# A change to a kernel

A Trainium2 kernel in raw Bass. Each change is traced through the code before it is run; then its result is given, and at the end why.

## The inputs

From the reference program:

~~~python
D_MODEL = 2048
BATCH = 1
SEQ = 256
DEPTH = 2
DEC_BATCH = 8
DEC_SEQ = 4
PAST_LEN = 1024
PAGE_SIZE = 128
D_A = D_MODEL // 2
A_GROUPS = 8
A_CHUNK = 128
B_HEADS = 8
B_HEAD_DIM = (D_MODEL // 2) // B_HEADS
D_B = B_HEADS * B_HEAD_DIM
MOBA_BLOCK = 256
MOBA_TOPK = 3
Q_BLOCK = 128
D_C = D_MODEL
CONV_W = 31
N_AB = (DEPTH + 1) // 2
N_CONV = DEPTH // 2
EPS = 1e-6
NEG = -1e30
kernel_name = 'hybrid_chunkmlp_moba_conformer_decode_step'
_drawn_inputs = setup_inputs
def setup_inputs(seed: int = 0) -> dict:
    key = jax.random.key(seed)
    ks = jax.random.split(key, 32)
    f = jnp.float32
    n_pages = PAST_LEN // PAGE_SIZE
    n_phys = (DEC_BATCH * n_pages * 5) // 4
    nrm = lambda k, s, sc: jax.random.normal(k, s, f) * sc
    d_ab_in = 3 * D_A + 4 * D_B
    perm = jax.random.permutation(ks[5], n_phys)[:DEC_BATCH * n_pages]
    return {
        'x_prompt': nrm(ks[0], (BATCH, SEQ, D_MODEL), 1.0),
        'x_sample': nrm(ks[1], (DEC_BATCH, DEC_SEQ, D_MODEL), 1.0),
        'cache_b_k': nrm(ks[2], (N_AB, n_phys, PAGE_SIZE, B_HEADS, B_HEAD_DIM), 1.0),
        'cache_b_v': nrm(ks[3], (N_AB, n_phys, PAGE_SIZE, B_HEADS, B_HEAD_DIM), 1.0),
        'state_c_conv': nrm(ks[4], (N_CONV, DEC_BATCH, CONV_W - 1, D_C), 0.5),
        'page_table': perm.reshape(DEC_BATCH, n_pages).astype(jnp.int32),
        'c_prompt': nrm(ks[6], (BATCH, D_MODEL), 1.0),
        'c_sample': nrm(ks[7], (DEC_BATCH, D_MODEL), 1.0),
        'ada_w': nrm(ks[8], (DEPTH, D_MODEL, 3 * D_MODEL), 0.5 * D_MODEL ** -0.5),
        'ada_b': nrm(ks[9], (DEPTH, 3 * D_MODEL), 0.01),
        'norm_g': 1.0 + nrm(ks[10], (DEPTH, D_MODEL), 0.05),
        'ab_w_in': nrm(ks[11], (N_AB, D_MODEL, d_ab_in), D_MODEL ** -0.5),
        'a_ln_g': 1.0 + nrm(ks[12], (N_AB, D_A), 0.05),
        'a_ln_b': nrm(ks[13], (N_AB, D_A), 0.05),
        'a_ws': nrm(ks[14], (N_AB, A_GROUPS, A_CHUNK, A_CHUNK), A_CHUNK ** -0.5),
        'a_bs': 1.0 + nrm(ks[15], (N_AB, A_GROUPS, A_CHUNK), 0.1),
        'ab_w_out': nrm(ks[16], (N_AB, D_A + D_B, D_MODEL), (D_A + D_B) ** -0.5),
        'c_w_in': nrm(ks[17], (N_CONV, D_MODEL, 3 * D_C), D_MODEL ** -0.5),
        'c_conv_w': nrm(ks[18], (N_CONV, CONV_W, D_C), CONV_W ** -0.5),
        'c_conv_b': nrm(ks[19], (N_CONV, D_C), 0.01),
        'c_ln_g': 1.0 + nrm(ks[20], (N_CONV, D_C), 0.05),
        'c_ln_b': nrm(ks[21], (N_CONV, D_C), 0.05),
        'c_w_out': nrm(ks[22], (N_CONV, D_C, D_MODEL), D_C ** -0.5),
        'final_norm_g': 1.0 + nrm(ks[23], (D_MODEL,), 0.05),
    }
def setup_inputs(seed=0):
    import zlib
    import numpy as np
    out = dict(_drawn_inputs(seed))
    spreads = {}
    factors = {'ada_b': 3.653, 'a_bs': 5.728, 'c_conv_b': 8.0, 'c_ln_g': 8.0, 'c_ln_b': 8.0}
    for name, (base, spread) in spreads.items():
        noise = np.random.default_rng([zlib.crc32(name.encode()), seed]).standard_normal(out[name].shape)
        drawn = base * np.exp(spread * noise) if base else spread * noise
        out[name] = __import__('jax').numpy.asarray(drawn.astype(out[name].dtype))
    for name, factor in factors.items():
        out[name] = (out[name] * factor).astype(out[name].dtype)
    return out
~~~

## The kernel

This version passes the check below. Parts that the changes do not touch are left out, as marked.

~~~python
from contextlib import ExitStack
import concourse.bass as bass
from concourse import mybir
F32 = mybir.dt.float32
F32R = mybir.dt.float32r
I32 = mybir.dt.int32
ACT = mybir.ActivationFunctionType
ALU = mybir.AluOpType
AX = mybir.AxisListType
P = 128
D = 2048
KC = D // P
SEQ = 256
NS, DS = 8, 4
SR0 = SEQ
R = SEQ + NS * DS
HEADS, HD = 8, 128
DA = 1024
GC = DA // P
# ... lines 20 to 24 left out
HALO = CW - 1
NC9 = 1 + NS
EPS = 1e-6
# ... lines 28 to 30 left out
PAIRS_QKV, PAIRS_REST, PAIRS_OUT, PAIRS_AB, PAIRS_Z = 12, 16, 8, 16, 8
P_QKV = 0
P_REST = P_QKV + PAIRS_QKV
P_OUT0 = P_REST + PAIRS_REST
P_AB = P_OUT0 + PAIRS_OUT
P_Z = P_AB + PAIRS_AB
P_OUT1 = P_Z + PAIRS_Z
X_QKV = 8
X_K = X_QKV + 6
X_REST = X_K + 8
X_OUT0 = X_REST + 12
X_AB = X_OUT0 + 2
A_QKV, A_REST, A_OUT0, A_AB = 8, 14, 18, 20
TAPROWS = 72
EXPOS = HALO + DS
def trunk(nc, x_prompt, x_sample, cache_k, cache_v, state_conv, page_table, c_prompt, c_sample, ada_w, ada_b,
# ... lines 47 to 65 left out
    with ExitStack() as ctx:
        def sb(name, shape, dt=F32):
            return ctx.enter_context(nc.sbuf_tensor(name, shape, dt))
        def sem(name):
            return ctx.enter_context(nc.semaphore(name))
        XT = sb("XT", [P, KC, R])
        HH = sb("HH", [P, KC, R], F32R)
        HL = sb("HL", [P, KC, R], F32R)
        NACT = 56 * R
        ACTS = sb("ACTS", [P, NACT])
        WRAW = sb("WRAW", [P, 4, 4, 256])
        WHI = sb("WHI", [P, 4, 4, 256], F32R)
        WLO = sb("WLO", [P, 4, 4, 256], F32R)
        XR = sb("XR", [P, 4, 2048])
        CT = sb("CT", [P, KC, 32])
        ADA = sb("ADA", [P, 48, NC9])
        VT = sb("VT", [P, 208])
        IDENT = sb("IDENT", [P, P])
# ... lines 84 to 89 stand in the diff
        RB = SCR[:, 0:R]
        SQ = [SCR[:, R:2 * R], SCR[:, 2 * R:3 * R]]
        ADAS = SCR[:, R:R + 512]
        PTAB = SCR[0:1, R + 512:R + 576].bitcast(I32)
        RZ = SCR[:, 0:2]
# ... lines 95 to 97 left out
        V_FIN = VT[:, 96:112]
        V_ADAB = VT[:, 112:208]
        def A(lo, n, parts=P):
            return ACTS[0:parts, lo:lo + n]
        def chunks(first, n):
            return A(first * R, n * R).rearrange("p (c r) -> p c r", r=R)
        Q, K, V = chunks(0, 8), chunks(8, 8), chunks(16, 8)
# ... lines 105 to 109 left out
        HOFF = KC * (SEQ + HALO + NS * EXPOS)
        HF = A(HOFF, KC * R).rearrange("p (c r) -> p c r", r=R)
        o = 24 * R
        KROW = [A(o, DA), A(o + 1024, DA), A(o + 2048, DA, 32)]
        VROW = [A(o + 3072, DA), A(o + 4096, DA)]
        PMASK = A(o + 5120, 384)
        PP = [A(o + 5504, 384), A(o + 5888, 384)]
        PPT = [A(o + 6272, 384), A(o + 6656, 384)]
# ... lines 118 to 145 left out
        GP = SEQ + HALO + NS * EXPOS
        GLU = A(0, KC * GP).rearrange("p (c n) -> p c n", n=GP)
        Y = HF
        STROW = [A(HOFF, D, 120), A(HOFF + D, D, 120)]
        EX = A(HOFF + KC * R, EXPOS * TAPROWS).rearrange("p (o l) -> p o l", l=TAPROWS)
        Z = XR[:].rearrange("p a n -> p (a n)")[:, 0:KC * R].rearrange("p (c r) -> p c r", r=R)
        YROW = [A(HOFF, D), A(HOFF + D, D), A(HOFF + 2 * D, D, 32)]
# ... lines 153 to 156 left out
        s_ident = sem("identity_built")
# ... lines 158 to 160 left out
        s_pmx, s_kv, s_res, s_res2, ada_part = (sem("pa_max"), sem("kv_stored"), sem("residual_added"),
# ... lines 162 to 165 left out
        cl_rdy, ln_mean, ln_y, ln_r, ln_s, ln_z, f_cpa, f_cpd, s_fin = (sem(n) for n in (
# ... lines 167 to 169 left out
        w_hi, w_lo, w_used = sem("w_hi"), sem("w_lo"), sem("w_used")
        acc_free = sem("acc_free")
        x_rdy = [sem(f"x_rdy{c}") for c in range(4)]
        x_used = sem("x_used")
        ada_cp, ada_tr, ada_done = sem("ada_copied"), sem("ada_turned"), sem("ada_done")
        s_sq, s_sqmm = sem("squares_ready"), sem("squares_summed")
        s_hf, s_hh, s_hl = sem("rows_normalised"), sem("input_hi"), sem("input_lo")
        s_act, s_dve, s_pool = sem("act_chain"), sem("dve_chain"), sem("pool_chain")
        s_stat, s_root = sem("statistic_ready"), sem("root_ready")
# ... lines 179 to 190 left out
        pts_rdy = sem("probs_staged")
        o_row, o_tr, o_cp = sem("o_row"), sem("o_turned"), sem("o_copied")
        g_ws, g_wst, g_wsc, g_act, g_vt, g_mix, g_bs = (sem("ws_masked"), sem("ws_turned"), sem("ws_copied"),
            sem("gate_acts"), sem("va_turned"), sem("mixed"), sem("bs_loaded"))
        st_ld, st_tr, st_cp = sem("state_loaded"), sem("state_turned"), sem("state_copied")
# ... lines 196 to 201 stand in the diff
        OUTS = [0]
        chain_n = {"act": 0, "dve": 0, "pool": 0}
        chain_sem = {"act": s_act, "dve": s_dve, "pool": s_pool}
        def link(eng, who, ins):
            chain_n[who] += 1
            ins.then_inc(chain_sem[who], 1)
            eng.wait_ge(chain_sem[who], chain_n[who])
        def bc(ap, shape):
            return ap.to_broadcast(shape)
        def part(ap):
            return ap.rearrange("p c (s i) -> p c s i", i=DS)
        def store(eng, dst, src):
            eng.dma_start(dst, src).then_inc(s_out, 16)
            OUTS[0] += 1
        def load_w(sp, p, c, w_v, col, first=False, turn=0):
# ... lines 217 to 220 left out
        def load_pair(sp, p, w_v, col, first=False, turn=0):
            for c in range(4):
                load_w(sp, p, c, w_v, col, first, turn)
        def split_hi(act, p, c, first=False):
            act.wait_ge(w_raw[c], 16 * p + 16)
            if not first:
                act.wait_ge(w_used, 4 * (p - 1) + c + 1)
            act.activation(WHI[:, c], WRAW[:, c], ACT.Copy).then_inc(w_hi, 1)
        def split_lo(eng, p, c):
            eng.wait_ge(w_hi, 4 * p + c + 1)
            eng.tensor_tensor(WLO[:, c], WRAW[:, c], WHI[:, c].bitcast(F32), ALU.subtract).then_inc(w_lo, 1)
        def split_hi4(act, p, first=False):
            for c in range(4):
                split_hi(act, p, c, first)
        def split_lo4(eng, p):
            for c in range(4):
                split_lo(eng, p, c)
        def products(pe, p, parity, inputs, first=False, turn=0):
            if not first:
                pe.wait_ge(acc_free, p - 1)
            for c in range(4):
                pe.wait_ge(w_lo, 4 * p + c + 1)
                pe.wait_ge(s_hl, inputs + 4 * c + 4)
                for kk in range(4):
                    k = 4 * ((c + turn) % 4) + kk
                    for n in range(2):
                        out = PS[:, ACC[2 * parity + n], 0:R]
                        whi, wlo = WHI[:, c, kk, n * P:(n + 1) * P], WLO[:, c, kk, n * P:(n + 1) * P]
                        s, e = c == 0 and kk == 0, c == 3 and kk == 3
                        pe.matmul(out, whi, HH[:, k, :], start=s, stop=False)
                        pe.matmul(out, whi, HL[:, k, :], start=False, stop=False)
                        last = pe.matmul(out, wlo, HH[:, k, :], start=False, stop=e)
                last.then_inc(w_used, 1)
        def copy_out(dve, p, parity, n):
            dve.wait_ge(w_used, 4 * p + 4)
            dst = A(n * R, 2 * R) if isinstance(n, int) else ACTS[:, bass.ds(n * R, 2 * R)]
            dve.tensor_copy(dst.rearrange("p (c r) -> p c r", r=R),
                            PS[:, 2 * parity:2 * parity + 2, 0:R]).then_inc(acc_free, 1)
        def add_gated(dve, p, parity, n, seq):
            dve.wait_ge(w_used, 4 * p + 4)
# ... lines 261 to 278 stand in the diff
                    sp.wait_ge(x_used, 4 * (quad - 1) + c + 1)
                for half in range(2):
                    k = 4 * c + 2 * half
                    sp.dma_start(XR[:, c, half * 1024:(half + 1) * 1024].rearrange("p (k n) -> p k n", k=2),
# ... lines 283 to 292 left out
        def ada_copy(act, quad, a, first=False):
            act.wait_ge(x_used, 4 * quad + 4)
            if not first:
                act.wait_ge(ada_tr, a)
            act.activation(ADAS, PS[:, M0, :], ACT.Copy).then_inc(ada_cp, 1)
        def ada_turn(pe, a, first=False):
# ... lines 299 to 303 left out
            last.then_inc(ada_tr, 1)
        def ada_reduce(dve, a, b, layer):
            dve.wait_ge(ada_tr, a + 1)
            dst = ADA[:, bass.ds(4 * b, 4), :]
            src = PS[:, M1, :].rearrange("p (m j r) -> p m r j", m=4, j=4)[:, :, 0:NC9, :]
            dve.tensor_reduce(dst, src, AX.X, ALU.add).then_inc(ada_part, 1)
            dve.wait_ge(ada_part, a + 1)
            bias = V_ADAB[:, bass.ds(48 * layer + 4 * b, 4)]
            dve.tensor_tensor(dst, dst, bc(bias.unsqueeze(2), [P, 4, NC9]), ALU.add).then_inc(ada_done, 1)
        def scale_times_gain(dve, layer):
            sc = ADA[:, 16:32, :]
            link(dve, "dve", dve.tensor_scalar(sc, sc, 1.0, None, ALU.add))
            link(dve, "dve", dve.tensor_tensor(sc, sc, bc(V_NORM[:, 16 * layer:16 * layer + 16].unsqueeze(2), [P, 16, NC9]), ALU.mult))
        def squares(act, src, n, base):
            for k in range(n):
                if base + k >= 2:
                    act.wait_ge(s_sqmm, base + k - 1)
                act.activation(SQ[k % 2], src[:, k, :], ACT.Square).then_inc(s_sq, 1)
        def sum_squares(pe, n, base, bank):
            for k in range(n):
                pe.wait_ge(s_sq, base + k + 1)
                pe.matmul(PS[:, bank, 0:R], ONES[:], SQ[k % 2], start=k == 0, stop=k == n - 1).then_inc(s_sqmm, 1)
        def variance_inverse(dve, base, bank, width, stat):
            dve.wait_ge(s_sqmm, base)
            link(dve, "dve", dve.tensor_scalar(RB, PS[:, bank, 0:R], 1.0 / width, EPS, ALU.mult, ALU.add))
            dve.reciprocal(RB, RB).then_inc(s_stat, 1)
        def root(act, n):
            act.wait_ge(s_stat, n)
            act.activation(RB, RB, ACT.Sqrt).then_inc(s_root, 1)
        def normalise(dve, n, base):
            dve.wait_ge(s_root, n)
            xs, hs = part(XT[:, :, SR0:R]), part(HF[:, :, SR0:R])
            link(dve, "dve", dve.tensor_tensor(HF[:, :, SR0:R], XT[:, :, SR0:R],
                                               bc(RB[:, SR0:R].unsqueeze(1), [P, KC, NS * DS]), ALU.mult))
            link(dve, "dve", dve.tensor_tensor(hs, hs, bc(ADA[:, 16:32, 1:NC9].unsqueeze(3), [P, KC, NS, DS]), ALU.mult))
            link(dve, "dve", dve.tensor_tensor(hs, hs, bc(ADA[:, 0:16, 1:NC9].unsqueeze(3), [P, KC, NS, DS]), ALU.add))
            for k in range(KC + 2):
                if k < KC:
                    dve.tensor_tensor(HF[:, k, 0:SEQ], XT[:, k, 0:SEQ], RB[:, 0:SEQ], ALU.mult).then_inc(s_hf, 1)
                if k >= 2:
                    lo_part(dve, HF, k - 2, k - 2, base + k - 2)
        def lo_part(dve, src, k, dst, count):
            dve.wait_ge(s_hh, count + 1)
            dve.tensor_tensor(HL[:, dst, :], src[:, k, :], HH[:, dst, :].bitcast(F32), ALU.subtract).then_inc(s_hl, 1)
        def modulate(act, hf_base, used):
            if used:
                act.wait_ge(w_used, used)
            for k in range(KC):
                act.wait_ge(s_hf, hf_base + k + 1)
                link(act, "act", act.activation(HF[:, k, 0:SEQ], HF[:, k, 0:SEQ], ACT.Identity,
                                                bias=ADA[:, k, 0:1], scale=ADA[:, 16 + k, 0:1]))
                act.activation(HH[:, k, :], HF[:, k, :], ACT.Copy).then_inc(s_hh, 1)
        def start_act(act):
            act.wait_ge(s_cz, 1)
            act.dma_start(CROW[0:1, :], c_prompt).then_inc(s_crow, 16)
            act.dma_start(CROW[1:NC9, :], c_sample).then_inc(s_crow, 16)
# ... lines 360 to 363 left out
            for t, rows in ((norm_g.rearrange("l (k p) -> (l k) p", p=P), 32),
# ... lines 365 to 370 left out
                act.dma_start(VROWS1[at:at + rows, :], t).then_inc(s_vec, 16)
# ... lines 372 to 379 left out
            with act.Fori(4, 6) as a:
                ada_copy(act, a, a)
            act.wait_ge(ada_tr, 6)
            act.wait_ge(s_setup_cp, 4 + KC)
            squares(act, XT, KC, 0)
            act.wait_ge(s_sqmm, KC)
            act.dma_start(PTAB, page_table.rearrange("(a s) t -> a (s t)", a=1)).then_inc(s_ptab, 16)
            with act.Fori(6, 8) as a:
                ada_copy(act, a, a)
            root(act, 1)
# ... lines 390 to 396 stand in the diff
            last.then_inc(s_setup_pe, 1)
            pe.wait_ge(s_vec, 9 * 16)
            pe.transpose(PS[:, M2, 0:112], VROWS1, IDENT[0:112, 0:112])
            pe.transpose(PS[:, M2, 112:208], VROWS2, IDENT[0:96, 0:96]).then_inc(s_setup_pe, 1)
            pe.wait_ge(s_setup_cp, 1)
            for k in range(KC):
                last = pe.transpose(PS[:, M3, k * CW:(k + 1) * CW], CWROW[:, k * P:(k + 1) * P], IDENT[0:CW, 0:CW])
            last.then_inc(s_setup_pe, 1)
            pe.wait_ge(s_consts, 1)
            pe.transpose(PS[:, ACC[3], 0:P], ROWSEED, IDENT[:]).then_inc(s_setup_pe, 1)
# ... lines 407 to 428 left out
        def start_dve(dve):
            dve.wait_ge(s_setup_pe, 1)
            dve.tensor_copy(CT[:], PS[:, M3, :].rearrange("p (k c) -> p k c", c=32)).then_inc(s_setup_cp, 1)
            dve.wait_ge(s_setup_pe, 2)
            dve.tensor_copy(VT[:], PS[:, M2, 0:208]).then_inc(s_setup_cp, 1)
            dve.wait_ge(s_setup_pe, 3)
            dve.tensor_copy(CWT[:], PS[:, M3, 0:KC * CW].rearrange("p (k c) -> p k c", c=CW)).then_inc(s_setup_cp, 1)
# ... lines 436 to 449 left out
            for k in range(KC):
                dve.wait_ge(s_setup_pe, 5 + k)
                dve.tensor_copy(XT[:, k, :], PS[:, ACC[k % 4], 0:R]).then_inc(s_setup_cp, 1)
            with dve.Fori(4, 6) as a:
                ada_reduce(dve, a, a, 0)
            variance_inverse(dve, KC, M3, D, 1)
            with dve.Fori(6, 8) as a:
                ada_reduce(dve, a, a, 0)
            dve.wait_ge(ada_done, 8)
            scale_times_gain(dve, 0)
            split_lo4(dve, 0)
            normalise(dve, 1, 0)
        def start_pool(pool):
            pool.memset(CROW, 0.0).then_inc(s_cz, 1)
            link(pool, "pool", pool.memset(IDENT[:], 0.0))
# ... lines 465 to 470 stand in the diff
                      allow_small_or_imprecise_dtypes=True)
            for h in range(HEADS):
                last = pool.memset(seed[32:33, :, h, :], SLOPES[h])
            link(pool, "pool", last)
            pool.sem_inc(s_consts, 1)
            pool.iota(BIAS, [[1, PAST]], base=-PAST, channel_multiplier=0, allow_small_or_imprecise_dtypes=True)
            pool.iota(IOTA4, [[0, NS], [1, DS]], base=0, channel_multiplier=0, allow_small_or_imprecise_dtypes=True)
            link(pool, "pool", pool.memset(OMASK, 0.0))
# ... lines 479 to 483 left out
            pool.sem_inc(s_consts, 1)
# ... lines 485 to 509 left out
        def qkv_dve(dve):
# ... lines 511 to 520 left out
            dve.wait_ge(acc_free, 12)
            dve.tensor_scalar(Q, Q, QSCALE, None, ALU.mult).then_inc(s_qs, 1)
        ROW_FILLS = ([(K, rt, half) for rt in range(3) for half in range(2)]
                     + [(V, rt, half) for rt in range(2) for half in range(2)])
        def rows_pe(pe):
            pe.wait_ge(acc_free, 12)
            for f, (t, rt, half) in enumerate(ROW_FILLS):
                if f >= 4:
                    pe.wait_ge((s_rowc, s_rowc2)[f % 2], (f - 4) // 2 + 1)
                rows = P if rt < 2 else NS * DS
# ... lines 531 to 538 left out
        def row_copy(eng, f):
            t, rt, half = ROW_FILLS[f]
            rows = P if rt < 2 else NS * DS
            dst = (KROW if f < 6 else VROW)[rt][:, half * 512:(half + 1) * 512]
# ... lines 543 to 563 left out
        def prompt_pe(pe):
# ... lines 565 to 568 left out
            for h in range(HEADS + 2):
                if h < HEADS:
                    if h >= 2:
                        pe.wait_ge(s_pb, h - 1)
                    bank = ACC[h % 2]
# ... lines 574 to 584 left out
                if 0 <= g < HEADS:
# ... lines 586 to 588 left out
                    bank, pt = (M2, M3)[g % 2], PPT[g % 2]
# ... lines 590 to 686 left out
        def kphase_act(act):
# ... lines 688 to 692 left out
            for b in range(2):
                with act.Fori(0, 4) as tp:
                    for j in range(4):
                        for hh in (0, 2):
                            dst = kt_wait(act, 4 * b + tp, j, hh)
# ... lines 698 to 705 left out
        def kphase_dve(dve):
# ... lines 707 to 722 left out
            for b in range(2):
                with dve.Fori(0, 4) as tp:
                    q = 4 * b + tp
                    for j in range(4):
                        for hh in (1, 3):
                            dst = kt_wait(dve, q, j, hh)
# ... lines 729 to 811 left out
        def o_place(dve, b):
            dve.wait_ge(o_tr, b + 1)
            for h in range(HEADS):
                src = PS[:, M2 + h // 4, (h % 4) * P:(h % 4 + 1) * P].rearrange("p (j g q) -> p j g q", j=4, g=HEADS)[:, :, h, :]
                dst = Q[:, h, SR0 + 16 * b:SR0 + 16 * b + 16].rearrange("p (j q) -> p j q", j=4)
# ... lines 817 to 847 left out
        MIXS = A(24 * R + 2048, 256).rearrange("p (g s t) -> p g s t", g=GC, s=NS)
        MIXT = A(16 * R + 2048, 256).rearrange("p (g s t) -> p g s t", g=GC, s=NS)
# ... lines 850 to 915 left out
        def gmlp_dve(dve):
            dve.wait_ge(g_mean, 1)
            link(dve, "dve", dve.tensor_scalar(RB, PS[:, M0, 0:R], 1.0 / DA, None, ALU.mult))
            dve.tensor_tensor(VA, VA, bc(RB.unsqueeze(1), [P, GC, R]), ALU.subtract).then_inc(g_ln, 1)
            dve.wait_ge(g_act, 3)
            dve.wait_ge(o_cp, 2)
            dve.tensor_tensor(Q, Q, ZB, ALU.mult).then_inc(g_yb, 1)
# ... lines 923 to 925 left out
            dve.wait_ge(s_root, 2)
            link(dve, "dve", dve.tensor_tensor(VA, VA, bc(RB.unsqueeze(1), [P, GC, R]), ALU.mult))
            for k in range(GC):
                dve.tensor_scalar(VA[:, k, :], VA[:, k, :], V_ALNG[:, k:k + 1], V_ALNB[:, k:k + 1], ALU.mult, ALU.add).then_inc(g_vn, 1)
            dve.wait_ge(g_wst, 1)
            dve.tensor_copy(WST, PS[:, M2:M3 + 1, :].rearrange("p a (g t) -> p (a g) t", t=P)).then_inc(g_wsc, 1)
            for x in range(2):
                dve.wait_ge(g_vt, 2 * x + 2)
                dve.tensor_copy(VAROW[:, x, 512:1024], PS[:, ACC[2 * x + 1], :]).then_inc(g_vcd, 1)
            dve.wait_ge(g_vt, 5)
            dve.tensor_copy(AVROW[:, 512:1024], PS[0:NS * DS, M3, :]).then_inc(g_av, 1)
# ... lines 937 to 940 left out
            for s in range(DS):
                n = DS - s
                w = W4.rearrange("p (g t s) -> p g t s", g=GC, t=DS)[:, :, s:, s].unsqueeze(2)
                dst = MIXS if s == 0 else MIXT
# ... lines 945 to 958 left out
            dve.tensor_tensor(VA, VA, ZA, ALU.mult).then_inc(g_ya, 1)
            for k in range(GC):
                lo_part(dve, VA, k, k, KC + GC + k)
        def out0_pe(pe):
            pe.wait_ge(g_mr, GC)
            with pe.Fori(0, 2) as i:
                p = P_OUT0 + 4 * i
                ada_sum_block(pe, X_OUT0 + i, A_OUT0 + i)
                products(pe, p, 0, KC, turn=2)
                products(pe, p + 1, 1, KC, turn=2)
# ... lines 969 to 995 stand in the diff
            pool.wait_ge(s_kv, 16 * 6)
            pool.memset(GLU[:, :, 0:HALO], 0.0).then_inc(s_zero, 1)
            for t in range(2):
                pool.dma_start(STROW[t], state_conv[0, 4 * t:4 * t + 4].rearrange("s w d -> (s w) d")).then_inc(st_ld, 16)
            store(pool, conv_sample[0, :, 0:HALO - DS, :], state_conv[0, :, DS:HALO, :])
        def state_pe(pe):
            pe.wait_ge(st_ld, 32)
            for f in range(8):
                t, g = f // 4, f % 4
                bank = (M2, M3)[f % 2]
                if f >= 2:
                    pe.wait_ge(st_cp, f - 1)
                for x in range(4):
                    last = pe.transpose(PS[:, bank, x * 120:(x + 1) * 120], STROW[t][:, (4 * g + x) * P:(4 * g + x + 1) * P],
                                        IDENT[0:120, 0:120])
                last.then_inc(st_tr, 1)
        def state_act(act):
            for f in range(8):
                t, g = f // 4, f % 4
                act.wait_ge(st_tr, f + 1)
                dst = GLU[:, 4 * g:4 * g + 4, SEQ + HALO:GP].rearrange("p c (s o) -> p c s o", o=EXPOS)
# ... lines 1017 to 1034 stand in the diff
            dve.tensor_copy(GLU[:, bass.ds(m, 2), HALO:HALO + SEQ], PS[:, 0:2, 0:SEQ])
            dst = GLU[:, bass.ds(m, 2), SEQ + HALO:GP].rearrange("p c (s o) -> p c s o", o=EXPOS)[:, :, :, HALO:EXPOS]
            dve.tensor_copy(dst, part(PS[:, 0:2, SR0:R])).then_inc(acc_free, 1)
        def glu_gate(dve, d):
            m = 2 * d
            dve.wait_ge(acc_free, P_AB + 2 * d + 2)
            sig = Y[:, bass.ds(m, 2), :]
            g = GLU[:, bass.ds(m, 2), HALO:HALO + SEQ]
            dve.tensor_tensor(g, g, sig[:, :, 0:SEQ], ALU.mult)
            g = GLU[:, bass.ds(m, 2), SEQ + HALO:GP].rearrange("p c (s o) -> p c s o", o=EXPOS)[:, :, :, HALO:EXPOS]
            dve.tensor_tensor(g, g, part(sig[:, :, SR0:R]), ALU.mult).then_inc(s_glu, 1)
        def sigmoid_b(act, d):
            act.wait_ge(w_used, 4 * (P_AB + 2 * d + 1) + 4)
            act.wait_ge(acc_free, P_AB + 2 * d + 1)
            act.activation(Y[:, bass.ds(2 * d, 2), :], PS[:, 2:4, 0:R], ACT.Sigmoid).then_inc(acc_free, 1)
        def spread(act, m, piece, first=False):
# ... lines 1051 to 1055 left out
            src = bass.AP(tensor=gp.tensor, offset=gp.offset, ap=[gp.ap[0], [1, hi - lo], [4, 64]])
            act.activation(EX[:, lo:hi, 0:64], src, ACT.Copy)
            srcs = g[:, SEQ + HALO:GP].rearrange("p (s o) -> p o s", o=EXPOS)[:, lo:hi, :]
            act.activation(EX[:, lo:hi, 64:TAPROWS], srcs, ACT.Copy).then_inc(s_ex, 1)
        TAPN = CW + 1
        def taps(dve, m, w0, w1):
            y = Y[:, bass.ds(m, 1), :].rearrange("p c r -> p (c r)")
            n0 = TAPN * m
            for w in range(w0, w1):
# ... lines 1065 to 1068 left out
                src = EX[:, w:w + DS, :].rearrange("p o l -> p (o l)")
                tap = CWT[:, bass.ds(m, 1), w:w + 1].rearrange("p a b -> p (a b)")
                dst = y if w % 2 == 0 else RB
# ... lines 1072 to 1077 left out
                else:
                    ins = dve.scalar_tensor_tensor(dst, src, tap, dst, ALU.mult, ALU.add)
                ins.then_inc(s_tap, 1)
            if w1 == CW:
                dve.wait_ge(s_tap, n0 + CW)
                dve.tensor_tensor(y, y, RB, ALU.add).then_inc(s_tap, 1)
# ... lines 1084 to 1095 left out
        def spread_part(act, m, p, s, last=False):
# ... lines 1097 to 1166 left out
        def z_act(act):
            for i in range(2):
                for s in range(4):
                    p = P_Z + 4 * i + s
                    act.wait_ge(w_used, 4 * p + 4)
                    n = 2 * (p - P_Z)
                    act.activation(Z[:, n:n + 2, :], PS[:, 2 * (s % 2):2 * (s % 2) + 2, 0:R], ACT.Silu).then_inc(acc_free, 1)
# ... lines 1174 to 1182 left out
        def cln_pool(pool):
            pool.wait_ge(s_tap, TAPN * KC)
            pool.tensor_copy(CL[:, :, 0:HALO], GLU[:, :, SEQ:SEQ + HALO])
            src = GLU[:, :, SEQ + HALO:GP].rearrange("p c (s o) -> p c s o", o=EXPOS)[:, :, :, HALO:EXPOS]
            pool.tensor_copy(CL[:, :, HALO:62].rearrange("p c (s i) -> p c s i", i=DS), src).then_inc(cl_rdy, 1)
        def cln_pe(pe):
            for k in range(KC):
                pe.wait_ge(s_tap, TAPN * (k + 1))
                last = pe.matmul(PS[:, M0, 0:R], ONES[:], Y[:, k, :], start=k == 0, stop=k == KC - 1)
            last.then_inc(ln_mean, 1)
            pe.wait_ge(cl_rdy, 1)
            pe.wait_ge(acc_free, P_OUT1)
# ... lines 1195 to 1208 stand in the diff
            for k in range(KC + 4):
                if k < KC:
                    dve.tensor_tensor(Y[:, k, :], Y[:, k, :], RB, ALU.mult).then_inc(ln_r, 1)
                if 2 <= k < KC + 2:
                    dve.wait_ge(ln_s, k - 1)
                    dve.tensor_tensor(YN[:, k - 2, :].rearrange("p (l i) -> p l i", i=DS),
                                      Y[:, k - 2, :].rearrange("p (i l) -> p l i", i=DS),
                                      Z[:, k - 2, :].rearrange("p (l i) -> p l i", i=DS), ALU.mult).then_inc(ln_z, 1)
# ... lines 1217 to 1223 stand in the diff
                    act.wait_ge(s_sqmm, base + k - 1)
                act.activation(SQ[k % 2], Y[:, k, :], ACT.Square).then_inc(s_sq, 1)
            root(act, 4)
            act.wait_ge(w_used, 4 * P_OUT1)
            for k in range(KC + 2):
                if k < KC:
                    act.wait_ge(ln_r, k + 1)
                    act.activation(Y[:, k, :], Y[:, k, :], ACT.Silu, bias=V_CLNB[:, k:k + 1], scale=V_CLNG[:, k:k + 1]).then_inc(ln_s, 1)
                if k >= 2:
                    act.wait_ge(ln_z, k - 1)
# ... lines 1234 to 1279 stand in the diff
            pool.wait_ge(cp_cp, 1)
            store(pool, conv_prompt[0, 0], CPROW[0:HALO])
            for s in range(NS):
                store(pool, conv_sample[0, s, HALO - DS:HALO, :], CPROW[HALO + DS * s:HALO + DS * s + DS])
        def rest_col(n):
            return 256 * (24 + n if n < 4 else n - 4)
        @block.sync
        def _(sp):
# ... lines 1288 to 1319 left out
            for i in range(8):
                load_pair(sp, P_OUT0 + i, wout_v, 256 * i, turn=2)
                if i in (1, 5):
                    load_ada(sp, X_OUT0 + 1 + i // 4, 1, 512 * (7 + i // 4))
            for i in range(4):
                for s in range(4):
                    d = 2 * i + s // 2
                    load_pair(sp, P_AB + 4 * i + s, cin_v, 256 * d + D * (s % 2))
                if i < 3:
                    load_ada(sp, X_AB + i + 1, 1, 512 * (9 + i))
            with sp.Fori(0, 8) as i:
# ... lines 1331 to 1344 stand in the diff
        def _(pe):
            start_pe(pe)
            qkv_pe(pe)
            rows_pe(pe)
            prompt_pe(pe)
            kphase_pe(pe)
            rest_pe(pe)
# ... lines 1352 to 1358 stand in the diff
            out1_pe(pe)
        @block.scalar
        def _(act):
            start_act(act)
# ... lines 1363 to 1424 left out
~~~

## The check

Each version is built for the chip and then run in the instruction-level simulator with its race detector on. The run must end, and the outputs must be finite and agree with the reference within bounds. A version can fail by a data race, a semaphore race, a deadlock, NaN or inf, wrong values, a read of memory that it has not written, or a refusal by the build. The simulator fills memory that was never written with NaN and refuses most reads of bytes that still belong to an earlier tile.

## Change 1, to the kernel above

~~~diff
--- before.py
+++ after.py
@@ -84,6 +84,7 @@
         ONES = sb("ONES", [P, P])
         SCR = sb("SCR", [P, 3 * R])
         CWT = sb("CWT", [P, KC, CW])
+        RT = sb("RT", [P, 4])
         PS = ctx.enter_context(nc.psum_tensor("PS", [P, 8, 512], F32))
         ACC = [0, 1, 2, 3]
         M0, M1, M2, M3 = 4, 5, 6, 7
@@ -196,6 +197,9 @@
         s_glu, s_ex, s_tap = sem("glu_ready"), sem("taps_spread"), sem("taps_done")
         cp_tr, cp_cp = sem("conv_rows_turned"), sem("conv_rows_copied")
         f_tr, f_row = sem("final_turned"), sem("final_scaled")
+        n1_sq, n1_add, n1_sum, n1_mod = sem("x1_squares"), sem("x1_squares_added"), sem("x1_squares_summed"), sem("x1_modulated")
+        n2_sq, n2_add, n2_sum = sem("x2_squares"), sem("x2_squares_added"), sem("x2_squares_summed")
+        f_end0, f_end1 = sem("y_by_dve"), sem("y_by_act")
         s_out = sem("outputs_stored")
         s_zero = sem("halo_zeroed")
         block = ctx.enter_context(nc.Block())
@@ -261,18 +265,18 @@
             if seq is not None:
                 dve.wait_ge(s_res, seq)
             gate = ADA[:, bass.ds(32 + n, 2), :]
-            tmp = RB[:, 0:64].rearrange("p (c s i) -> p c s i", c=2, i=DS)
             acc = PS[:, 2 * parity:2 * parity + 2, SR0:R]
-            dve.tensor_tensor(tmp, part(acc), bc(gate[:, :, 1:NC9].unsqueeze(3), [P, 2, NS, DS]),
+            dve.tensor_tensor(part(acc), part(acc), bc(gate[:, :, 1:NC9].unsqueeze(3), [P, 2, NS, DS]),
                               ALU.mult).then_inc(s_res2, 1)
             for x in range(2):
                 xt = XT[:, bass.ds(n + x, 1), 0:SEQ].rearrange("p c r -> p (c r)")
                 g0 = ADA[:, bass.ds(32 + n + x, 1), 0:1].rearrange("p a b -> p (a b)")
-                last = dve.scalar_tensor_tensor(xt, PS[:, 2 * parity + x, 0:SEQ], g0, xt, ALU.mult, ALU.add)
-            last.then_inc(acc_free, 1)
+                dve.scalar_tensor_tensor(xt, PS[:, 2 * parity + x, 0:SEQ], g0, xt, ALU.mult, ALU.add)
             dve.wait_ge(s_res2, (0 if seq is None else seq) + 1)
             xs = XT[:, bass.ds(n, 2), SR0:R]
-            dve.tensor_tensor(xs, xs, tmp.rearrange("p c s i -> p c (s i)"), ALU.add).then_inc(s_res, 1)
+            dve.tensor_tensor(xs, acc, xs, ALU.add).then_inc(s_res, 1)
+            dve.wait_ge(s_res, (0 if seq is None else seq) + 1)
+            dve.sem_inc(acc_free, 1)
         def load_ada(sp, quad, layer, col, first=False):
             for c in range(4):
                 if not first:
@@ -390,7 +394,7 @@
             split_hi4(act, 0, first=True)
             modulate(act, 0, 0)
         def start_pe(pe):
-            pe.wait_ge(s_ident, 2)
+            pe.wait_ge(s_ident, 3)
             pe.wait_ge(s_silu, 1)
             for k in range(KC):
                 last = pe.transpose(PS[:, M3, k * 32:(k + 1) * 32], CROW[:, k * P:(k + 1) * P], IDENT[0:32, 0:32])
@@ -465,6 +469,7 @@
             pool.affine_select(out=IDENT[:], in_=IDENT[:], compare_op=ALU.not_equal, fill=1.0, base=0,
                                pattern=[[-1, P]], channel_multiplier=1).then_inc(s_ident, 1)
             pool.memset(ONES[:], 1.0).then_inc(s_ident, 1)
+            pool.memset(RT[:], 1.0).then_inc(s_ident, 1)
             link(pool, "pool", pool.memset(ROWSEED, 0.0))
             seed = ROWSEED.rearrange("p (j h q) -> p j h q", j=4, h=HEADS)
             pool.iota(ROWSEED[0:1, :], [[0, 4], [0, HEADS], [1, DS]], base=0, channel_multiplier=0,
@@ -969,27 +974,41 @@
                 ada_turn(pe, A_OUT0 + i)
                 products(pe, p + 2, 0, KC, turn=2)
                 products(pe, p + 3, 1, KC, turn=2)
+        SQ2 = [A(13536 + 2 * R * x, 2 * R).rearrange("p (c r) -> p c r", r=R) for x in range(3)]
+        S2 = A(13536 + 6 * R, 2 * R).rearrange("p (c r) -> p c r", r=R)
+        def pair_square(act, x):
+            act.wait_ge(s_res, x + 1)
+            if x >= 3:
+                act.wait_ge(n1_add, x - 2)
+            act.activation(SQ2[x % 3], XT[:, 2 * x:2 * x + 2, :], ACT.Square).then_inc(n1_sq, 1)
+        def pair_add(dve, x):
+            dve.wait_ge(n1_sq, x + 1)
+            if x == 0:
+                dve.tensor_copy(S2, SQ2[0]).then_inc(n1_add, 1)
+            else:
+                dve.wait_ge(n1_add, x)
+                dve.tensor_tensor(S2, S2, SQ2[x % 3], ALU.add).then_inc(n1_add, 1)
         def out0_act(act):
-            for i in range(2):
-                p = P_OUT0 + 4 * i
-                if i:
-                    split_hi4(act, p)
-                ada_copy(act, X_OUT0 + i, A_OUT0 + i)
-                split_hi4(act, p + 1)
-                split_hi4(act, p + 2)
-                split_hi4(act, p + 3)
+            for x in range(8):
+                if x:
+                    split_hi4(act, P_OUT0 + x)
+                if x in (0, 4):
+                    ada_copy(act, X_OUT0 + x // 4, A_OUT0 + x // 4)
+                if x >= 2:
+                    pair_square(act, x - 2)
         def out0_dve(dve):
-            for i in range(4):
-                p = P_OUT0 + 2 * i
-                if i:
+            for x in range(8):
+                p = P_OUT0 + x
+                if x:
                     split_lo4(dve, p)
-                    add_gated(dve, p - 1, 1, 4 * i - 2, 2 * i - 1)
-                if i in (1, 3):
-                    ada_reduce(dve, A_OUT0 + i // 2, 6 + i // 2, 1)
-                split_lo4(dve, p + 1)
-                add_gated(dve, p, 0, 4 * i, 2 * i if i else None)
+                    add_gated(dve, p - 1, (x - 1) % 2, 2 * x - 2, x - 1 if x > 1 else None)
+                if x in (2, 6):
+                    ada_reduce(dve, A_OUT0 + x // 4, 6 + x // 4, 1)
+                if x >= 3:
+                    pair_add(dve, x - 3)
             add_gated(dve, P_AB - 1, 1, 14, 7)
-            scale_times_gain(dve, 1)
+            for x in range(5, 8):
+                pair_add(dve, x)
         def state_pool(pool):
             pool.wait_ge(s_hl, 2 * KC)
             pool.wait_ge(g_avst, 16)
@@ -1017,18 +1036,51 @@
                 act.activation(dst[:, :, 4 * t:4 * t + 4, 0:HALO],
                                PS[:, (M2, M3)[f % 2], 0:480].rearrange("p (c s w) -> p c s w", c=4, w=HALO),
                                ACT.Copy).then_inc(st_cp, 1)
+        def norm1_pe(pe):
+            pe.wait_ge(n1_add, 8)
+            pe.wait_ge(st_cp, 8)
+            for x in range(2):
+                last = pe.matmul(PS[:, M3, 0:R], ONES[:], S2[:, x, :], start=x == 0, stop=x == 1)
+            last.then_inc(n1_sum, 1)
         def norm1_act(act):
+            pair_square(act, 6)
+            pair_square(act, 7)
+            act.activation(RT[:, 3:4], RT[:, 3:4], ACT.Sqrt)
             split_hi4(act, P_AB)
-            act.wait_ge(s_res, 8)
-            act.wait_ge(ada_tr, A_AB)
-            squares(act, XT, KC, KC + GC)
-            act.wait_ge(s_sqmm, 2 * KC + GC)
             root(act, 3)
-            modulate(act, KC, 4 * P_AB)
+            act.wait_ge(w_used, 4 * P_AB)
+            for k in range(KC):
+                if k % 2 == 0:
+                    act.wait_ge(s_hf, KC + k // 4 + 1)
+                    link(act, "act", act.activation(HF[:, k, 0:SEQ], HF[:, k, 0:SEQ], ACT.Identity,
+                                                    bias=ADA[:, k, 0:1], scale=ADA[:, 16 + k, 0:1]))
+                else:
+                    act.wait_ge(n1_mod, k // 2 + 1)
+                act.activation(HH[:, k, :], HF[:, k, :], ACT.Copy).then_inc(s_hh, 1)
         def norm1_dve(dve):
-            variance_inverse(dve, 2 * KC + GC, M3, D, 3)
+            scale_times_gain(dve, 1)
+            dve.wait_ge(n1_sum, 1)
+            link(dve, "dve", dve.tensor_scalar(RB, PS[:, M3, 0:R], 1.0 / D, EPS, ALU.mult, ALU.add))
+            dve.reciprocal(RB, RB).then_inc(s_stat, 1)
             dve.wait_ge(st_tr, 8)
-            normalise(dve, 3, 2 * KC)
+            dve.wait_ge(s_root, 3)
+            for q in range(5):
+                if q < 4:
+                    ks = slice(4 * q, 4 * q + 4)
+                    hs = part(HF[:, ks, SR0:R])
+                    link(dve, "dve", dve.tensor_tensor(HF[:, ks, SR0:R], XT[:, ks, SR0:R],
+                                                       bc(RB[:, SR0:R].unsqueeze(1), [P, 4, NS * DS]), ALU.mult))
+                    link(dve, "dve", dve.tensor_tensor(hs, hs, bc(ADA[:, 16 + 4 * q:20 + 4 * q, 1:NC9].unsqueeze(3), [P, 4, NS, DS]), ALU.mult))
+                    link(dve, "dve", dve.tensor_tensor(hs, hs, bc(ADA[:, 4 * q:4 * q + 4, 1:NC9].unsqueeze(3), [P, 4, NS, DS]), ALU.add))
+                    dve.tensor_tensor(HF[:, ks, 0:SEQ], XT[:, ks, 0:SEQ], bc(RB[:, 0:SEQ].unsqueeze(1), [P, 4, SEQ]),
+                                      ALU.mult).then_inc(s_hf, 1)
+                    dve.wait_ge(s_hf, KC + q + 1)
+                    for k in (4 * q + 1, 4 * q + 3):
+                        dve.tensor_scalar(HF[:, k, 0:SEQ], HF[:, k, 0:SEQ], ADA[:, 16 + k, 0:1], ADA[:, k, 0:1],
+                                          ALU.mult, ALU.add).then_inc(n1_mod, 1)
+                if q:
+                    for k in range(4 * q - 4, 4 * q):
+                        lo_part(dve, HF, k, k, 2 * KC + k)
         def glu_in(dve, d):
             m = 2 * d
             dve.wait_ge(w_used, 4 * (P_AB + 2 * d) + 4)
@@ -1195,14 +1247,14 @@
             for k in range(KC):
                 last = pe.transpose(PS[0:62, ACC[k // 4], (k % 4) * P:(k % 4 + 1) * P], CL[:, k, :], IDENT[:])
             last.then_inc(cp_tr, 1)
-            sum_squares(pe, KC, 2 * KC + GC, M1)
+            sum_squares(pe, KC, KC + GC, M1)
             pe.wait_ge(cp_cp, 1)
         def cln_dve(dve):
             dve.wait_ge(ln_mean, 1)
             link(dve, "dve", dve.tensor_scalar(RB, PS[:, M0, 0:R], 1.0 / D, None, ALU.mult))
             for k in range(KC):
                 dve.tensor_tensor(Y[:, k, :], Y[:, k, :], RB, ALU.subtract).then_inc(ln_y, 1)
-            variance_inverse(dve, 3 * KC + GC, M1, D, 4)
+            variance_inverse(dve, 2 * KC + GC, M1, D, 4)
             dve.wait_ge(s_root, 4)
             dve.wait_ge(cl_rdy, 1)
             dve.wait_ge(cp_tr, 1)
@@ -1217,7 +1269,7 @@
                 if k >= 4:
                     lo_part(dve, YN, k - 4, k - 4, 3 * KC + k - 4)
         def cln_act(act):
-            base = 2 * KC + GC
+            base = KC + GC
             for k in range(KC):
                 act.wait_ge(ln_y, k + 1)
                 if k >= 2:
@@ -1234,46 +1286,108 @@
                     act.activation(HH[:, k - 2, :], YN[:, k - 2, :], ACT.Copy).then_inc(s_hh, 1)
             act.wait_ge(cp_tr, 1)
             act.activation(CPROW.rearrange("p (a n) -> p a n", a=4), PS[0:62, 0:4, :], ACT.Copy).then_inc(cp_cp, 1)
+        YF = chunks(0, KC)
+        SF = SCR[:, R:3 * R].rearrange("p (c r) -> p c r", r=R)
+        RSUM = PS[:, ACC[0], 0:3]
+        def final_turn(pe, f):
+            g, rt = f // 3, f % 3
+            rows = P if rt < 2 else NS * DS
+            pe.wait_ge(f_row, 4 * g + 4)
+            if f >= 2:
+                pe.wait_ge((f_cpa, f_cpd)[f % 2], f // 2)
+            for x in range(4):
+                last = pe.transpose(PS[0:rows, FB[f], x * P:(x + 1) * P], YF[:, 4 * g + x, rt * P:rt * P + rows], IDENT[:])
+            last.then_inc(f_tr, 1)
+        FB = [(M0, M1)[f % 2] for f in range(9)] + [M0, M1, ACC[1]]
         def out1_pe(pe):
-            with pe.Fori(0, 4) as i:
-                products(pe, P_OUT1 + 2 * i, 0, 3 * KC)
-                products(pe, P_OUT1 + 2 * i + 1, 1, 3 * KC)
-            sum_squares(pe, KC, 3 * KC + GC, M0)
-            for f in range(12):
-                rt, g = f // 4, f % 4
+            for x in range(8):
+                products(pe, P_OUT1 + x, x % 2, 3 * KC)
+                if x in (3, 5, 7):
+                    for f in range(3 * (x - 3) // 2, 3 * (x - 3) // 2 + 3):
+                        final_turn(pe, f)
+            pe.wait_ge(acc_free, P_OUT1 + 7)
+            for f in range(9, 12):
+                final_turn(pe, f)
+            pe.wait_ge(n2_add, 8)
+            for rt in range(3):
                 rows = P if rt < 2 else NS * DS
-                pe.wait_ge(f_row, 4 * g + 4)
-                if f >= 8:
-                    pe.wait_ge((f_cpa, f_cpd)[f % 2], (f - 8) // 2 + 1)
-                for x in range(4):
-                    bank = (ACC + [M1, M2, M3, M0])[f % 8]
-                    last = pe.transpose(PS[0:rows, bank, x * P:(x + 1) * P], YF[:, 4 * g + x, rt * P:rt * P + rows], IDENT[:])
-                last.then_inc(f_tr, 1)
-        YF = chunks(0, KC)
+                for x in range(2):
+                    last = pe.matmul(PS[0:rows, ACC[0], rt:rt + 1], SF[:, x, rt * P:rt * P + rows], ONES[:, 0:1],
+                                     start=x == 0, stop=x == 1)
+            last.then_inc(n2_sum, 1)
+        def last_square(act, x):
+            act.wait_ge(s_res, 8 + x + 1)
+            if x:
+                act.wait_ge(n2_add, x)
+            act.activation(PS[:, M2:M3 + 1, 0:R], XT[:, 2 * x:2 * x + 2, :], ACT.Square).then_inc(n2_sq, 1)
+            for k in (2 * x, 2 * x + 1):
+                act.activation(YF[:, k, :], XT[:, k, :], ACT.Identity, scale=V_FIN[:, k:k + 1]).then_inc(f_row, 1)
+        def last_add(dve, x):
+            dve.wait_ge(n2_sq, x + 1)
+            if x == 0:
+                dve.tensor_copy(SF, PS[:, M2:M3 + 1, 0:R]).then_inc(n2_add, 1)
+            else:
+                dve.wait_ge(n2_add, x)
+                dve.tensor_tensor(SF, PS[:, M2:M3 + 1, 0:R], SF, ALU.add).then_inc(n2_add, 1)
+        def row_view(f):
+            g, rt = f // 3, f % 3
+            rows = P if rt < 2 else NS * DS
+            return YROW[rt][:, 512 * g:512 * g + 512], PS[0:rows, FB[f], :], rows, rt
         def out1_act(act):
-            with act.Fori(1, 8) as i:
-                split_hi4(act, P_OUT1 + i)
-            act.wait_ge(s_res, 16)
-            squares(act, XT, KC, 3 * KC + GC)
-            root(act, 5)
-            for f in range(0, 12, 2):
-                final_copy(nc.scalar, act, f).then_inc(f_cpa, 1)
-        def final_copy(eng, q, f):
-            rt, g = f // 4, f % 4
-            rows = P if rt < 2 else NS * DS
-            q.wait_ge(f_tr, f + 1)
-            dst, src = YROW[rt][:, g * 512:(g + 1) * 512], PS[0:rows, (ACC + [M1, M2, M3, M0])[f % 8], :]
-            return eng.activation(dst, src, ACT.Copy) if eng is nc.scalar else eng.tensor_copy(dst, src)
+            for x in range(8):
+                if x < 7:
+                    split_hi4(act, P_OUT1 + x + 1)
+                if x:
+                    last_square(act, x - 1)
+                if x in (4, 6):
+                    for f in range(3 * (x - 4) // 2, 3 * (x - 4) // 2 + 3):
+                        if f % 2 == 0:
+                            row_copy_out(act, f)
+            last_square(act, 7)
+            act.activation(RT[:, 3:4], RT[:, 3:4], ACT.Sqrt)
+            for f in (6, 8):
+                row_copy_out(act, f)
+            act.wait_ge(s_stat, 5)
+            act.activation(RT[:, 0:3], RT[:, 0:3], ACT.Sqrt).then_inc(s_root, 1)
+            act.wait_ge(s_root, 5)
+            act.wait_ge(f_cpd, 4)
+            act.activation(YROW[1][:, 0:1536], YROW[1][:, 0:1536], ACT.Identity, scale=RT[:, 1:2])
+            act.wait_ge(f_tr, 11)
+            dst, src, rows, rt = row_view(10)
+            act.activation(dst, src, ACT.Identity, scale=RT[0:rows, rt:rt + 1]).then_inc(f_end1, 1)
+        def row_copy_out(act, f):
+            act.wait_ge(f_tr, f + 1)
+            dst, src, rows, rt = row_view(f)
+            act.activation(dst, src, ACT.Copy).then_inc(f_cpa, 1)
+        def row_copy_dve(dve, f):
+            dve.wait_ge(f_tr, f + 1)
+            dst, src, rows, rt = row_view(f)
+            dve.tensor_copy(dst, src).then_inc(f_cpd, 1)
         def out1_dve(dve):
-            with dve.Fori(0, 4) as i:
-                add_gated(dve, P_OUT1 + 2 * i, 0, 4 * i, 8 + 2 * i)
-                add_gated(dve, P_OUT1 + 2 * i + 1, 1, 4 * i + 2, 9 + 2 * i)
-            variance_inverse(dve, 4 * KC + GC, M0, D, 5)
+            for x in range(8):
+                add_gated(dve, P_OUT1 + x, x % 2, 2 * x, 8 + x)
+                if x:
+                    last_add(dve, x - 1)
+                if x in (4, 6):
+                    for f in range(3 * (x - 4) // 2, 3 * (x - 4) // 2 + 3):
+                        if f % 2:
+                            row_copy_dve(dve, f)
+            dve.memset(RT[:, 0:3], 1.0)
+            last_add(dve, 7)
+            row_copy_dve(dve, 7)
+            dve.wait_ge(n2_sum, 1)
+            dve.tensor_scalar(RT[:, 0:2], PS[:, ACC[0], 0:2], 1.0 / D, EPS, ALU.mult, ALU.add)
+            link(dve, "dve", dve.tensor_scalar(RT[0:NS * DS, 2:3], PS[0:NS * DS, ACC[0], 2:3], 1.0 / D, EPS, ALU.mult, ALU.add))
+            dve.reciprocal(RT[:, 0:3], RT[:, 0:3]).then_inc(s_stat, 1)
             dve.wait_ge(s_root, 5)
-            for k in range(KC):
-                dve.scalar_tensor_tensor(YF[:, k, :], XT[:, k, :], V_FIN[:, k:k + 1], RB, ALU.mult, ALU.mult).then_inc(f_row, 1)
-            for f in range(1, 12, 2):
-                final_copy(nc.vector, dve, f).then_inc(f_cpd, 1)
+            dve.wait_ge(f_cpa, 5)
+            dve.wait_ge(f_tr, 12)
+            dve.wait_ge(f_cpd, 4)
+            for rt in (0, 2):
+                rows = P if rt < 2 else NS * DS
+                dve.tensor_scalar(YROW[rt][:, 0:1536], YROW[rt][:, 0:1536], RT[0:rows, rt:rt + 1], None, ALU.mult)
+                dst, src, rows, rt = row_view(9 + rt)
+                dve.tensor_scalar(dst, src, RT[0:rows, rt:rt + 1], None, ALU.mult).then_inc(f_end0, 1)
         def out1_pool(pool):
             with pool.Fori(1, 8) as i:
                 split_lo4(pool, P_OUT1 + i)
@@ -1331,14 +1445,11 @@
                 load_pair(sp, P_Z + i, cin_v, 2 * D + 256 * i)
             with sp.Fori(0, 8) as i:
                 load_pair(sp, P_OUT1 + i, cout_v, 256 * i)
-            sp.wait_ge(f_cpa, 2)
-            sp.wait_ge(f_cpd, 2)
+            sp.wait_ge(f_end0, 1)
             sp.dma_start(yp_v[0:P], YROW[0]).then_inc(s_fin, 16)
-            sp.wait_ge(f_cpa, 4)
-            sp.wait_ge(f_cpd, 4)
+            sp.wait_ge(f_end1, 1)
             sp.dma_start(yp_v[P:2 * P], YROW[1]).then_inc(s_fin, 16)
-            sp.wait_ge(f_cpa, 6)
-            sp.wait_ge(f_cpd, 6)
+            sp.wait_ge(f_end0, 2)
             sp.dma_start(ys_v, YROW[2]).then_inc(s_fin, 16)
             sp.wait_ge(s_fin, 48)
         @block.tensor
@@ -1352,7 +1463,7 @@
             gmlp_pe(pe)
             out0_pe(pe)
             state_pe(pe)
-            sum_squares(pe, KC, KC + GC, M3)
+            norm1_pe(pe)
             ab_pe(pe)
             z_pe(pe)
             cln_pe(pe)
~~~

### Trace

1. The diff in order.
 - New SBUF `RT` [P,4] and new semaphores n1_*, n2_*, `f_end0`, `f_end1`.
 - `add_gated`: the sample product stays in PSUM instead of `RB`; `acc_free` becomes a `sem_inc` after a wait on `s_res`.
 - `s_ident` wait goes to 3, with a pool memset of `RT`.
 - out0: squares pair by pair in `SQ2`/`S2` at ACTS 13536; loops unrolled to 8 trips.
 - norm1: ones-matmul of `S2` into M3, groups of four chunks, odd chunks modulated by dve.
 - cln: square bases lowered by KC.
 - out1: squares through M2/M3 into `SF`; transposes of `YF` interleaved with the products, banks `FB`; row scale in `RT`.
 - sync: output DMAs wait on `f_end0`/`f_end1`; `norm1_pe` replaces a `sum_squares`.

2. `add_gated`. Does the in-place PSUM product lose order? `s_res2` rises on its completion, and `wait_ge(s_res2, seq+1)` precedes the read of `acc`. The last add has one PSUM input (`acc`) and one SBUF input (`xs`), which fits the Trainium skill's PSUM page (one PSUM tensor input per VectorE instruction). `acc_free` rises only after `s_res` reaches seq+1, so banks are released after every read. Counts: out0 passes seq None,1,...,6, then 7, giving `s_res` = 8; out1 passes 8..15, giving 16.

3. `RT`. The pool memset raises `s_ident` to 3 before PE starts, and the act reads are far downstream of PE's setup increments. Its bytes are written before the first Sqrt.

4. Out0 space. R = 288; HOFF = 16·558 = 8928; HF ends at 13536. `SQ2` covers 13536..15264 and `S2` covers 15264..15840, below 16128. `STROW` ends at 13024, so state loads miss them. The old tenants above 13536 are partly in omitted lines; the first square waits `s_res` >= 1, after all dve gate work.

5. Out0 waits. Act square j waits `s_res` >= j+1 and, for j>=3, `n1_add` >= j-2. j=3 reuses slot 0 after add 0, done by dve at x=3; act reaches it at x=5. j=7 waits `n1_add` >= 5, met by add 4 at dve x=7. Dve adds 5..7 follow the last gated add. No cycle here.

6. Norm1. `norm1_pe` waits `n1_add` 8 and `st_cp` 8, so M3 has been emptied. `s_hf` runs 17..20: chunk 0 waits 17, chunk 12 waits 20. Odd k waits `n1_mod` k//2+1: k=1 gives 1, k=7 gives 4, k=15 gives 8; dve produces odd chunks in that order. `lo_part` waits `s_hh` 32+k+1, unchanged. `HF` writes still follow `st_tr` 8, and `HH` writes follow `w_used` 4·P_AB. This closes.

7. Cln bases. Earlier squares are 16+8 = 24 = KC+GC. The cln squares end at 40 = 2KC+GC, the new dve wait. Consistent.

8. Out1, PE side. P_OUT1 = 12+16+8+16+8 = 60. PE runs pairs 60, 61, 62, 63 (x = 0..3), then at x=3 `final_turn` for f = 0, 1, 2. f=0 and f=1 wait only `f_row` >= 4. f=2 adds `pe.wait_ge((f_cpa, f_cpd)[f % 2], f // 2)`, that is `f_cpa` >= 1. Only after it does PE run pair 64.

9. Can act provide `f_cpa` = 1 by then? The first increment is `row_copy_out(act, 0)`, in trip x=4 of `out1_act`. Before it in the same trip stands `split_hi4(act, P_OUT1 + 5)`, p = 65. Its c=0 wait is `act.wait_ge(w_used, 4 * (p - 1) + c + 1)` = 257. PE has finished pairs 0..63 with four increments each, so `w_used` = 256. Increment 257 is chunk 0 of pair 64, which PE issues only after f=2.

10. Is there another route? Act's trips 0..3 wait at most 4·63+4 = 256 in `split_hi4(P_OUT1+4)`, so act does reach trip 4. `last_square(0)` and `last_square(1)` run in trips 1 and 2, giving `f_row` = 4, so PE does reach f=2. No other printed line increments `f_cpa`, and `w_used` comes from PE products. Both queues issue in order, as the Trainium skill's overview describes for separate instruction streams joined only by semaphores. The cycle is closed: PE waits act's f=0 copy, and act waits PE's pair 64.

11. Remaining out1 places. For f=9, `FB` gives M0, whose last tenant is f=8 read by act, yet the wait is on `f_cpd` >= 4; that order is missing and would be a bank race. For f=11 the wait is `f_cpd` >= 5, while dve copies only f = 1, 3, 5, 7, four increments: another hang. Both lie beyond step 9's point and are never reached.

12. Are races likely before that point in out1? `last_square` writes M2/M3 after `n2_add` x, and `SF` reuses the SQ area whose PE reads ended with `s_sqmm` 40. `YF` writes follow `s_res` 9, after dve's cln work. Nothing printed opens there. The PE/act cycle at x=3/x=4 holds on every schedule and precedes the f=9 race, so the forecast is that the run stops with PE on `f_cpa` and act on `w_used`.

Verdict before the run: it deadlocks (chance of passing: 2 in 100).

### Result

The version deadlocked.

~~~text
DeadlockException: Deadlock detected!
simulate(): machine quiescent with 15 timeline(s) still parked — deadlock:
  Core 0: PE waits for ACT, ACT waits for PE.
  The program has branches, so an instruction said to be still to come may never run.
  Core 0: PE is stuck at I-7052 (Matmult, kernel.py:1299): final_by_act (Sem132) is 0 and must be >= 1. ACT I-9086 (Activation, kernel.py:1361) would add 1, but comes 11 instructions after I-9070, where ACT is stuck; 4 more instructions would add to it.
  Core 0: ACT is stuck at I-9070 (Activation, kernel.py:232): w_used (Sem141) is 256 and must be >= 257. PE I-7082 (Matmult, kernel.py:256) would add 1, but comes 28 instructions after I-7052, where PE is stuck; 15 more instructions would add to it.
  Core 0: DVE is stuck at I-12114 (EventSemaphore, just before kernel.py:269): w_used (Sem141) is 256 and must be >= 26
~~~

## Trying a fix

Step 9 found it: PE at line 1299 needs final_by_act (`f_cpa`) >= 1, while ACT at line 232 needs w_used 257, with 256 reached. The copies must move one trip earlier. Step 11's slips need mending too: f=9 and f=10 wait on swapped counters, and f=11 awaits a fifth `f_cpd`.

~~~diff
--- before.py
+++ after.py
@@ -1294,5 +1294,7 @@
             rows = P if rt < 2 else NS * DS
             pe.wait_ge(f_row, 4 * g + 4)
-            if f >= 2:
+            if f in (9, 10):
+                pe.wait_ge((f_cpd, f_cpa)[f % 2], (4, 5)[f % 2])
+            elif 2 <= f < 9:
                 pe.wait_ge((f_cpa, f_cpd)[f % 2], f // 2)
             for x in range(4):
@@ -1340,6 +1342,6 @@
                 if x:
                     last_square(act, x - 1)
-                if x in (4, 6):
-                    for f in range(3 * (x - 4) // 2, 3 * (x - 4) // 2 + 3):
+                if x in (3, 5):
+                    for f in range(3 * (x - 3) // 2, 3 * (x - 3) // 2 + 3):
                         if f % 2 == 0:
                             row_copy_out(act, f)
@@ -1369,6 +1371,6 @@
                 if x:
                     last_add(dve, x - 1)
-                if x in (4, 6):
-                    for f in range(3 * (x - 4) // 2, 3 * (x - 4) // 2 + 3):
+                if x in (3, 5):
+                    for f in range(3 * (x - 3) // 2, 3 * (x - 3) // 2 + 3):
                         if f % 2:
                             row_copy_dve(dve, f)
~~~

ACT's copies in trip 3 follow only pair 63, so PE gets `f_cpa` 1 before pair 64; trip 5 matches PE's second group. f=9 now waits for f=8's copy (`f_cpa` 5), f=10 for f=7's (`f_cpd` 4), and f=11 uses ACC[1], freed by `acc_free` 67. The main risk is a race in omitted lines, likely over the ACTS bytes from 13536 or those of `YF` and `YROW`, which the deadlock could have hidden. Chance of passing: 77 in 100.

The patched version passed the check.

The run ended and passed, so both engines get through the product loop; the patched version was not run on a chip. The patch cures the cycle. No run tested the f=9 to f=11 waits alone. "The copies must move one trip earlier" is too strong: turning f=2 after pair 64 would also open it. As in change 1, PE waits between pairs 63 and 64 until f=0 is copied. The forecast's race risk guessed at left-out lines.

## Why change 1 failed

The rule comes from the code: on in-order queues joined by semaphores, a wait may not depend on an increment that stands behind a wait for the waiter's own later work. Before the change, `out1_pe` turned rows only after all products and `sum_squares`, and `out1_act` copied only after all its splits. A chip would hang too, since the Trainium skill's page "Trainium Architecture — The Big Picture" gives each engine its own stream, synchronised only by semaphores.

The trace in hindsight. The forecast was right, and steps 8 to 10 decided it. Step 11's two further faults were never reached in the first run. The trace did not mention a second cycle: f=5 at x=5 needed `f_cpd` >= 2, the copy of f=3, which DVE made only after the gated add of pair 66. The patched version opens it as well, because DVE's copy of f=3 moves to trip 5, behind pair 65 only. Step 4 leaned on left-out lines for the old tenants above 13536; the patched version keeps those places and passes the race detector.

To carry over. When transposes that reuse banks are interleaved into a product loop, check that the copy freeing a reused bank sits, on its own engine's queue, before any wait that needs a later product than the one preceding the transpose that reuses the bank.
